# Forget-gate bias rows kept on chip and broadcast by matmul; half of the last head pair's probability transposes moved from DMA to TensorE

A Trainium2 kernel in Tile, reviewed for correctness before it was run.

## The reference

~~~python
import jax, jax.numpy as jnp
from jax import lax
import numpy as np
D_MODEL = 1024
BATCH = 1
SEQ = 2048
DEPTH = 1
PLE_DIM = 256
D_MIX = D_MODEL
FOX_HEADS = 8
FOX_HEAD_DIM = 64
FOX_WIDTH = FOX_HEADS * FOX_HEAD_DIM
MLSTM_HEADS = 4
MLSTM_HEAD_DIM = 128
MLSTM_WIDTH = MLSTM_HEADS * MLSTM_HEAD_DIM
CONV_WIDTH = 4
D_FF = 4 * D_MODEL
Q_BLOCK = 128
CHUNK = 128
EPS = 1e-6
IN_SIZES = (FOX_WIDTH, FOX_WIDTH, FOX_WIDTH, FOX_HEADS,
            MLSTM_WIDTH, MLSTM_WIDTH, MLSTM_WIDTH, MLSTM_HEADS, MLSTM_HEADS, MLSTM_WIDTH)
IN_COLS = int(sum(IN_SIZES))
IN_SPLITS = tuple(int(s) for s in np.cumsum(IN_SIZES)[:-1])
kernel_name = "hymba_fox_mlstm_sqrelu_ple"
def rmsnorm(x, g):
    xf = x.astype(jnp.float32)
    y = xf * lax.rsqrt(jnp.mean(xf * xf, axis=-1, keepdims=True) + EPS)
    return (y * g.astype(jnp.float32)).astype(x.dtype)
def head_rmsnorm(h, g):
    B, S, H, d = h.shape
    hf = h.astype(jnp.float32)
    y = hf * lax.rsqrt(jnp.mean(hf * hf, axis=-1, keepdims=True) + EPS)
    return y.reshape(B, S, H * d) * g.astype(jnp.float32)
def causal_conv(u, w):
    K = w.shape[0]
    S = u.shape[1]
    up = jnp.pad(u, ((0, 0), (K - 1, 0), (0, 0)))
    out = up[:, 0:S] * w[0]
    for j in range(1, K):
        out = out + up[:, j:j + S] * w[j]
    return out
def fox_attention(q, k, v, f_pre):
    B, S, H, d = q.shape
    nb = S // Q_BLOCK
    log_f = jax.nn.log_sigmoid(f_pre.astype(jnp.float32))
    c = jnp.cumsum(log_f, axis=1).transpose(0, 2, 1)
    kh = k.transpose(0, 2, 1, 3)
    vh = v.transpose(0, 2, 1, 3)
    qb = q.reshape(B, nb, Q_BLOCK, H, d).transpose(1, 0, 3, 2, 4)
    cb = c.reshape(B, H, nb, Q_BLOCK).transpose(2, 0, 1, 3)
    kpos = jnp.arange(S)
    scale = d ** -0.5
    def block(args):
        qi, ci, i = args
        s = jnp.einsum('bhqd,bhkd->bhqk', qi, kh).astype(jnp.float32) * scale
        s = s + ci[..., :, None] - c[:, :, None, :]
        qpos = i * Q_BLOCK + jnp.arange(Q_BLOCK)
        s = jnp.where(kpos[None, :] <= qpos[:, None], s, -jnp.inf)
        pr = jax.nn.softmax(s, axis=-1).astype(vh.dtype)
        return jnp.einsum('bhqk,bhkd->bhqd', pr, vh)
    o = lax.map(block, (qb, cb, jnp.arange(nb)))
    return o.transpose(1, 0, 3, 2, 4).reshape(B, S, H, d)
def mlstm_chunkwise(q, k, v, i_pre, f_pre):
    B, S, H, d = q.shape
    L = CHUNK
    nc = S // L
    f32 = jnp.float32
    def to_chunks(a):
        a = a.reshape((B, nc, L, H) + a.shape[3:])
        return jnp.moveaxis(a, (1, 3), (0, 2))
    qc = to_chunks(q.astype(f32))
    kc = to_chunks(k.astype(f32) * (d ** -0.5))
    vc = to_chunks(v.astype(f32))
    ic = to_chunks(i_pre.astype(f32))
    fc = to_chunks(jax.nn.log_sigmoid(f_pre.astype(f32)))
    causal = jnp.tril(jnp.ones((L, L), dtype=bool))
    def step(carry, xs):
        C, n, m = carry
        qi, ki, vi, ii, fi = xs
        b = jnp.cumsum(fi, axis=-1)
        Dm = b[..., :, None] - b[..., None, :] + ii[..., None, :]
        Dm = jnp.where(causal, Dm, -jnp.inf)
        inter = b + m[..., None]
        mt = jnp.maximum(inter, jnp.max(Dm, axis=-1))
        w_inter = jnp.exp(inter - mt)
        w_intra = jnp.exp(Dm - mt[..., None])
        sqk = jnp.einsum('bhtd,bhsd->bhts', qi, ki) * w_intra
        num = (w_inter[..., None] * jnp.einsum('bhtd,bhde->bhte', qi, C)
               + jnp.einsum('bhts,bhse->bhte', sqk, vi))
        den = w_inter * jnp.einsum('bhtd,bhd->bht', qi, n) + jnp.sum(sqk, axis=-1)
        h = num / jnp.maximum(jnp.abs(den), jnp.exp(-mt))[..., None]
        bL = b[..., -1]
        g = bL[..., None] - b + ii
        m_new = jnp.maximum(bL + m, jnp.max(g, axis=-1))
        decay = jnp.exp(bL + m - m_new)
        wk = jnp.exp(g - m_new[..., None])[..., None] * ki
        C_new = decay[..., None, None] * C + jnp.einsum('bhsd,bhse->bhde', wk, vi)
        n_new = decay[..., None] * n + jnp.sum(wk, axis=2)
        return (C_new, n_new, m_new), h
    init = (jnp.zeros((B, H, d, d), f32), jnp.zeros((B, H, d), f32), jnp.zeros((B, H), f32))
    _, hs = lax.scan(step, init, (qc, kc, vc, ic, fc))
    hs = jnp.moveaxis(hs, (0, 2), (1, 3)).reshape(B, S, H, d)
    return hs
def setup_inputs(seed: int = 0) -> dict:
    key = jax.random.key(seed)
    ks = jax.random.split(key, 20)
    f32 = jnp.float32
    nrm = lambda k, shape, s: jax.random.normal(k, shape, f32) * s
    gain = lambda k, shape: 1.0 + 0.02 * jax.random.normal(k, shape, f32)
    return {
        "x": jax.random.normal(ks[0], (BATCH, SEQ, D_MODEL), f32),
        "p": jax.random.normal(ks[1], (DEPTH, BATCH, SEQ, PLE_DIM), f32),
        "w_in": nrm(ks[2], (DEPTH, D_MODEL, IN_COLS), D_MODEL ** -0.5),
        "b_fox_f": 3.0 + 0.5 * jax.random.normal(ks[3], (DEPTH, FOX_HEADS), f32),
        "b_mlstm_i": nrm(ks[4], (DEPTH, MLSTM_HEADS), 0.1),
        "b_mlstm_f": jnp.linspace(3.0, 6.0, MLSTM_HEADS, dtype=f32)[None, :]
                     + 0.1 * jax.random.normal(ks[5], (DEPTH, MLSTM_HEADS), f32),
        "w_conv": nrm(ks[6], (DEPTH, CONV_WIDTH, 2 * MLSTM_WIDTH), CONV_WIDTH ** -0.5),
        "g_mix": gain(ks[7], (DEPTH, D_MODEL)),
        "g_fox_out": gain(ks[8], (DEPTH, FOX_WIDTH)),
        "g_mlstm_out": gain(ks[9], (DEPTH, MLSTM_WIDTH)),
        "w_out": nrm(ks[10], (DEPTH, D_MIX, D_MODEL), D_MIX ** -0.5),
        "g_mlp": gain(ks[11], (DEPTH, D_MODEL)),
        "w_up": nrm(ks[12], (DEPTH, D_MODEL, D_FF), D_MODEL ** -0.5),
        "w_down": nrm(ks[13], (DEPTH, D_FF, D_MODEL), D_FF ** -0.5),
        "w_ple": nrm(ks[14], (DEPTH, PLE_DIM, D_MODEL), PLE_DIM ** -0.5),
        "g_ple": gain(ks[15], (DEPTH, D_MODEL)),
        "w_ple_gate": nrm(ks[16], (DEPTH, D_MODEL, D_MODEL), D_MODEL ** -0.5),
        "g_final": gain(ks[17], (D_MODEL,)),
    }
def reference(x, p, w_in, b_fox_f, b_mlstm_i, b_mlstm_f, w_conv, g_mix, g_fox_out,
              g_mlstm_out, w_out, g_mlp, w_up, w_down, w_ple, g_ple, w_ple_gate, g_final):
    B, S, _ = x.shape
    for i in range(DEPTH):
        h = rmsnorm(x, g_mix[i])
        z = h @ w_in[i]
        (fq, fk, fv, ff, mq, mk, mv, mi, mf, mo) = jnp.split(z, IN_SPLITS, axis=-1)
        fox = fox_attention(fq.reshape(B, S, FOX_HEADS, FOX_HEAD_DIM),
                            fk.reshape(B, S, FOX_HEADS, FOX_HEAD_DIM),
                            fv.reshape(B, S, FOX_HEADS, FOX_HEAD_DIM),
                            ff + b_fox_f[i])
        fox_out = head_rmsnorm(fox, g_fox_out[i])
        qk = jax.nn.silu(causal_conv(jnp.concatenate([mq, mk], axis=-1), w_conv[i]))
        mq_c, mk_c = jnp.split(qk, 2, axis=-1)
        ml = mlstm_chunkwise(mq_c.reshape(B, S, MLSTM_HEADS, MLSTM_HEAD_DIM),
                             mk_c.reshape(B, S, MLSTM_HEADS, MLSTM_HEAD_DIM),
                             mv.reshape(B, S, MLSTM_HEADS, MLSTM_HEAD_DIM),
                             mi + b_mlstm_i[i], mf + b_mlstm_f[i])
        ml_out = head_rmsnorm(ml, g_mlstm_out[i]) * jax.nn.sigmoid(mo.astype(jnp.float32))
        mix = jnp.concatenate([fox_out, ml_out], axis=-1).astype(x.dtype)
        x = x + mix @ w_out[i]
        hm = rmsnorm(x, g_mlp[i])
        x = x + jnp.square(jax.nn.relu(hm @ w_up[i])) @ w_down[i]
        gate = jax.nn.sigmoid(rmsnorm(x, g_ple[i]) @ w_ple_gate[i])
        x = x + gate * (p[i] @ w_ple[i])
    return rmsnorm(x, g_final)
_first_inputs = setup_inputs
def setup_inputs(seed=0):
    import zlib
    import numpy as np
    out = dict(_first_inputs(seed))
    spreads = {}
    factors = {'b_mlstm_i': 8.0,
     'g_mix': 2.721,
     'g_fox_out': 5.182,
     'g_mlstm_out': 8.0,
     'g_mlp': 3.679,
     'g_ple': 8.0,
     'g_final': 2.86}
    for name, (base, spread) in spreads.items():
        noise = np.random.default_rng([zlib.crc32(name.encode()), seed]).standard_normal(out[name].shape)
        drawn = base * np.exp(spread * noise) if base else spread * noise
        out[name] = __import__('jax').numpy.asarray(drawn.astype(out[name].dtype))
    for name, factor in factors.items():
        out[name] = (out[name] * factor).astype(out[name].dtype)
    return out
_drawn_inputs = setup_inputs
def setup_inputs(seed=0):
    import zlib
    import numpy as np
    out = dict(_drawn_inputs(seed))
    spreads = {}
    factors = {'b_mlstm_i': 200.0,
     'g_fox_out': 43.836,
     'g_mlstm_out': 64.902,
     'g_ple': 200.0,
     'g_final': 23.256,
     'g_mlp': 3.66,
     'w_ple_gate': 22.864,
     'p': 8.0,
     'w_ple': 8.0}
    for name, (base, spread) in spreads.items():
        noise = np.random.default_rng([zlib.crc32(name.encode()), seed]).standard_normal(out[name].shape)
        drawn = base * np.exp(spread * noise) if base else spread * noise
        out[name] = __import__('jax').numpy.asarray(drawn.astype(out[name].dtype))
    for name, factor in factors.items():
        out[name] = (out[name] * factor).astype(out[name].dtype)
    return out
~~~

## The kernel before

This version passed the check below.

Parts that the change does not touch are left out, as marked.

~~~python
from contextlib import ExitStack
import concourse.bass as bass
import concourse.bass_isa as bass_isa
import concourse.tile as tile
from concourse import mybir
from concourse.masks import make_identity
from concourse._compat import with_exitstack
F32 = mybir.dt.float32
F16 = mybir.dt.float16
BF16 = mybir.dt.bfloat16
I32 = mybir.dt.int32
AF = mybir.ActivationFunctionType
ALU = mybir.AluOpType
AX = mybir.AxisListType
PSUM = bass.MemoryType.PSUM
DRAM = bass.MemoryType.DRAM
P = 128
D = 1024
S = 2048
KT = D // P
NT = S // P
G = 4
GT = S // G
FH = 8
FD = 64
MH = 4
MD = 128
FF = 4096
PD = 256
EPS = 1e-6
YS = 2.0 ** 10
ZB = 4
SB = 3
RC = 2.0
SPB = 4
TOT = 60.0
LK = 3
DM = 8
LAG = 3
PHB = 4
PTB = 3
PD_ = 3
FE = 16.0
FT = 55.0
LN_P = 15 * 0.6931471805599453
FQ, FK, FV, FFG = 0, 512, 1024, 1536
MQ, MK, MV, MI, MF, MO = 1544, 2056, 2568, 3080, 3084, 3088
@with_exitstack
def hybrid_layer(ctx, tc, x, p, w_in, b_fox_f, b_mlstm_i, b_mlstm_f, w_conv, g_mix,
# ... lines 50 to 52 left out
    V, A, T, PE, SP = nc.vector, nc.scalar, nc.gpsimd, nc.tensor, nc.sync
# ... lines 54 to 62 left out
    const = ctx.enter_context(tc.tile_pool(name="const", bufs=1))
    small = ctx.enter_context(tc.tile_pool(name="small", bufs=2))
    wst = ctx.enter_context(tc.tile_pool(name="wst", bufs=1))
    whl = ctx.enter_context(tc.tile_pool(name="whl", bufs=2))
    tp = ctx.enter_context(tc.tile_pool(name="tp", bufs=4))
    dr = ctx.enter_context(tc.tile_pool(name="dr", bufs=1, space=DRAM))
    psz = ctx.enter_context(tc.tile_pool(name="psz", bufs=ZB, space=PSUM))
    def phase(name, bufs, space=None):
        kw = dict(space=space) if space is not None else dict(side="right")
        return tc.tile_pool(name=name, bufs=bufs, reuse_waits="tile", **kw)
    ident = const.tile([P, P], F32, name="ident")
    make_identity(nc, ident)
    mneg = const.tile([P, P], F32, name="mneg")
# ... lines 76 to 78 left out
    identb = const.tile([P, P], BF16, name="identb")
    V.tensor_copy(identb, ident)
    fneg = const.tile([P, P], BF16, name="fneg")
# ... lines 82 to 84 left out
    def rstd_of(v, w, name, c=1.0):
        r = small.tile([P, w], F32, tag="r_r%d" % w, name=name + "_r")
        t = small.tile([P, w], F32, tag="r_t%d" % w, name=name + "_t")
# ... lines 88 to 95 left out
    def pow2_scale(mx, npart, name):
        al = small.tile([P, npart], F32, tag="w_al%d" % npart, name=name + "_al")
        T.partition_all_reduce(al, mx, P, bass_isa.ReduceOp.max)
        V.tensor_scalar_max(al, al, 2.0 ** -30)
        pw = small.tile([P, npart], F32, tag="w_pw%d" % npart, name=name + "_pw", bufs=6)
        V.tensor_scalar(pw.bitcast(I32), al.bitcast(I32), 0x7F800000, None, op0=ALU.bitwise_and)
        sc = small.tile([P, npart], F32, tag="w_sc%d" % npart, name=name + "_sc")
# ... lines 103 to 105 left out
    def w_load(w, cols, name, pool=None, k0=0, kn=KT):
        st = (pool or wst).tile([P, kn, len(cols), cols[0][1]], F32, tag="st",
# ... lines 108 to 113 left out
    def prep_w(w, cols, g, name, st=None, k0=0, kn=KT, hl=None):
# ... lines 115 to 118 left out
        mx = small.tile([P, KT, npart], F32, tag="w_mx%d" % npart, name=name + "_mx")[:, 0:kn]
# ... lines 120 to 122 left out
        mp = small.tile([P, npart], F32, tag="w_mp%d" % npart, name=name + "_mp")
# ... lines 124 to 126 left out
        gs = small.tile([P, KT, npart], F32, tag="w_gs%d" % npart, name=name + "_gs")[:, 0:kn]
# ... lines 128 to 130 left out
        if hl is None:
            hl = whl.tile([P, 2, kn, npart * wd], F16, tag="hl" if big else "hlg",
                          name=name + "_hl", bufs=2 if big else 1)
        sf = st.rearrange("p k n w -> p k (n w)")
        A.copy(hl[:, 0], sf)
        V.tensor_sub(hl[:, 1], sf, hl[:, 0])
        return hl, pw
    def prep_rows(w, r0, name, pool):
        st = wst.tile([P, 2, D], F32, tag="st", name=name + "_st", bufs=1)
        SP.dma_start(out=st, in_=w[r0:r0 + 256, :].rearrange("(k p) n -> p k n", p=P))
        mx = small.tile([P, 1], F32, tag="w_mp1", name=name + "_mx")
        V.tensor_reduce(mx, st, axis=AX.XY, op=ALU.max, apply_absolute_value=True)
        pw, sc = pow2_scale(mx, 1, name)
        hl = pool.tile([P, 2, 2, D], F16, tag="hl", name=name + "_hl")
        A.activation(hl[:, 0], st, AF.Copy, scale=sc)
        V.scalar_tensor_tensor(hl[:, 1], st, sc, hl[:, 0], ALU.mult, ALU.subtract)
        return hl, pw
    def scaled(pw, c, name, npart=2):
        r = small.tile([P, npart], F32, tag="inv%d" % npart, name=name, bufs=6)
        V.tensor_scalar_mul(r, pw, c)
        return r
    PASSES = ((0, 0), (0, 1), (1, 0))
    def sumsq(pool, acc, src, name):
        jk = pool.tile([P, GT], F32, tag="r", name=name, bufs=3)
        A.activation(jk[:, 0:src.shape[-1]], src, AF.Square, accum_out=acc)
    def norm_T(pool, yp, g, xs, nm, ss=None):
        yt = tp.tile([P, 2, KT, GT], F16, tag="T", name=f"{nm}t{g}")
        if ss is None:
            ss = small.tile([P, 4, 2], F32, tag="x_ss", name=f"{nm}ss{g}")
            for t in range(4):
                for i in range(2):
                    sumsq(pool, ss[:, t, i:i + 1], xs[t][:, i * GT:(i + 1) * GT],
                          f"{nm}jk{g}_{t}_{i}")
        sv = small.tile([P, 4], F32, tag="x_sv", name=f"{nm}sv{g}")
# ... lines 165 to 167 left out
        for t in range(4):
            if t % 2 == 0:
                y2 = yp.tile([P, 2, 2, D], F16, tag="hl", name=f"{nm}y{g}_{t}")
            yy = y2[:, t % 2]
            A.activation(yy[:, 0], xs[t], AF.Copy, scale=rs[:, t:t + 1])
            V.scalar_tensor_tensor(yy[:, 1], xs[t], rs[:, t:t + 1], yy[:, 0],
                                   ALU.mult, ALU.subtract)
            SP.dma_start_transpose(
                out=yt.rearrange("p a k s -> p (a k) s")[:, :, t * P:(t + 1) * P],
                in_=yy.rearrange("p a d -> p (a d)"))
        return yt[:, 0], yt[:, 1]
    qk_cols = [[(MQ + h * MD, MD), (MK + h * MD, MD)] for h in range(MH)]
    vo_cols = [[(MV + h * MD, MD), (MO + h * MD, MD)] for h in range(MH)]
    yT = []
    sl = ctx.enter_context(phase("sl", 1))
    with phase("p0", 2) as p0:
        xs = []
        def x_load(n):
            for t in range(len(xs), len(xs) + n):
                xt = p0.tile([P, D], F32, tag="x", name=f"x_{t}", bufs=8)
                SP.dma_start(out=xt, in_=x[t * P:(t + 1) * P, :])
                xs.append(xt)
        def x_norm(g):
            yT.append(norm_T(p0, p0, g, xs[4 * g:4 * g + 4], "y"))
        x_load(4)
        grow = p0.tile([64, P], F32, name="grow", bufs=1)
# ... lines 194 to 199 left out
        gps = psz.tile([P, 512], F32, tag="z", name="gps")
        PE.transpose(out=gps[:, 0:64], in_=grow, identity=ident[0:64, 0:64])
        gt = const.tile([P, 64], F32, name="gt")
        V.tensor_copy(gt, gps[:, 0:64])
        g_mix_t, g_out_t, g_mlp_t, g_ple_t = (gt[:, 8 * i:8 * i + 8] for i in range(4))
        wc = gt[:, 32:64].rearrange("p (j k) -> p j k", j=4)
        brow = const.tile([P, 16], F32, name="brow")
        A.dma_start(out=brow[:, 0:8], in_=b_fox_f[0].partition_broadcast(P))
        A.dma_start(out=brow[:, 8:12], in_=b_mlstm_f[0].partition_broadcast(P))
        A.dma_start(out=brow[:, 12:16], in_=b_mlstm_i[0].partition_broadcast(P))
        st_qk = w_load(w_in, qk_cols[0], "wqk0", p0)
        x_load(4)
# ... lines 212 to 220 left out
    def z_feature(hl, m, g, name):
        ps = psz.tile([P, GT], F32, tag="z", name=name)
        i = 0
        for kt in range(KT):
            for a, b in PASSES:
                PE.matmul(ps, lhsT=hl[:, a, kt, m * P:(m + 1) * P], rhs=yT[g][b][:, kt, :],
                          start=i == 0, stop=i == 3 * KT - 1)
                i += 1
        return ps
    def z_token(hl, t, name, n=256):
        ps = psz.tile([P, GT], F32, tag="z", name=name)
        g, o = t // 4, (t % 4) * P
        i = 0
        for kt in range(KT):
            for a, b in PASSES:
                PE.matmul(ps[:, 0:n], lhsT=yT[g][b][:, kt, o:o + P], rhs=hl[:, a, kt, 0:n],
                          start=i == 0, stop=i == 3 * KT - 1)
                i += 1
        return ps
    crow = dr.tile([P, P], F32, name="crow")
    mrow = dr.tile([64, P], F32, name="mrow")
    mixd = dr.tile([KT, P, 2, S], F16, name="mixd")
    pled = dr.tile([S, D], F32, name="pled")
    wod = dr.tile([S, D], F32, name="wod")
    class Carve:
        def __init__(self, tiles):
            self.tiles, self.at = list(tiles), 0
        def tile(self, shape, dt, name):
# ... lines 249 to 251 left out
            if self.at + n > self.tiles[0].shape[-1]:
                self.tiles.pop(0)
                self.at = 0
            r = self.tiles[0][0:shape[0], self.at:self.at + n]
            self.at += n
            if len(shape) == 3:
                r = r.rearrange("p (a b) -> p a b", a=shape[1])
            return r
    def gates(gp, gpp):
        ones = gp.tile([P, P], F32, name="ones")
        V.memset(ones, 1.0)
        tri = gp.tile([P, P], F32, name="tri")
# ... lines 264 to 267 left out
        gz = gpp.tile([P, NT, 16], F32, tag="m", name="gz")
        for t in range(NT):
            g, o = t // 4, (t % 4) * P
            i = 0
            for kt in range(KT):
                for a, b in PASSES:
                    PE.matmul(gz[:, t, :], lhsT=yT[g][b][:, kt, o:o + P], rhs=hlg[:, a, kt, :],
                              start=i == 0, stop=i == 3 * KT - 1)
                    i += 1
        gl = gp.tile([P, NT, 16], F32, name="gl")
        V.tensor_mul(gl.rearrange("p t (n w) -> p t n w", n=2),
                     gz.rearrange("p t (n w) -> p t n w", n=2),
                     invg.unsqueeze(1).unsqueeze(3).to_broadcast([P, NT, 2, 8]))
        lx = gp.tile([P, NT, 12], F32, name="lx")
        V.tensor_add(lx[:, :, 0:8], gl[:, :, 0:8],
                     brow[:, 0:8].unsqueeze(1).to_broadcast([P, NT, 8]))
        V.tensor_add(lx[:, :, 8:12], gl[:, :, 12:16],
                     brow[:, 8:12].unsqueeze(1).to_broadcast([P, NT, 4]))
        gi = gp.tile([P, NT, 4], F32, name="gi")
        V.tensor_add(gi, gl[:, :, 8:12], brow[:, 12:16].unsqueeze(1).to_broadcast([P, NT, 4]))
        lxf = lx.rearrange("p t n -> p (t n)")
        na = gp.tile([P, NT * 12], F32, name="na")
        V.scalar_tensor_tensor(na, lxf, -1.0, lxf, ALU.mult, ALU.min)
        e0 = gp.tile([P, NT * 12], F32, name="e0")
        A.activation(e0, na, AF.Exp)
        e1 = gp.tile([P, NT * 12], F32, name="e1")
# ... lines 294 to 300 left out
        z2 = gp.tile([P, NT * 12], F32, name="z2")
# ... lines 302 to 307 left out
        lf = gp.tile([P, NT * 12], F32, name="lf")
        V.scalar_tensor_tensor(lf, e1, -2.0, lxf, ALU.mult, ALU.add)
        cps = gpp.tile([P, 2, 256], F32, tag="m", name="cps")
        PE.matmul(cps[:, 0, 0:NT * 12], lhsT=tri, rhs=lf, start=True, stop=True)
        PE.matmul(cps[:, 1, 0:NT * 12], lhsT=ones, rhs=lf, start=True, stop=True)
        bl = gp.tile([P, NT, 12], F32, name="bl")
        V.tensor_copy(bl, cps[:, 0, 0:NT * 12].rearrange("p (t n) -> p t n", n=12))
        tot = gp.tile([P, NT, 12], F32, name="tot")
        V.tensor_copy(tot, cps[:, 1, 0:NT * 12].rearrange("p (t n) -> p t n", n=12))
        tf = gp.tile([P, FH, NT], F32, name="tf")
        V.tensor_copy(tf, tot[:, :, 0:8].rearrange("p t n -> p n t"))
        keep = gp.tile([P, FH, NT], F32, name="keep")
        V.memset(keep, 1.0)
        V.memset(keep[:, :, 0:1], 0.0)
        cs = gp.tile([P, FH, NT], F32, name="cs")
        V.tensor_tensor_scan(cs.rearrange("p n t -> p (n t)"), keep.rearrange("p n t -> p (n t)"),
                             tf.rearrange("p n t -> p (n t)"), 0.0, ALU.mult, ALU.add)
        V.tensor_sub(cs, cs, tf)
        cf = gp.tile([P, FH, NT], F32, name="cf")
        V.tensor_add(cf, cs, bl[:, :, 0:8].rearrange("p t n -> p n t"))
        tps = gpp.tile([P, 512], F32, tag="m", name="tps")
        PE.transpose(out=tps[:, 0:P], in_=cf.rearrange("p n t -> p (n t)"), identity=ident)
        crs = gp.tile([P, P], F32, name="crs")
        V.tensor_copy(crs, tps[:, 0:P])
        SP.dma_start(out=crow, in_=crs)
        bm = bl[:, :, 8:12]
        V.tensor_sub(a_s, gi, bm)
        am = gp.tile([P, NT, MH], F32, name="am")
        T.partition_all_reduce(am.rearrange("p t n -> p (t n)"),
                               a_s.rearrange("p t n -> p (t n)"), P, bass_isa.ReduceOp.max)
        mnew = gp.tile([P, NT, MH], F32, name="mnew")
# ... lines 339 to 341 left out
        mpv = gp.tile([P, NT, MH], F32, name="mpv")
        V.memset(mpv[:, 0, :], 0.0)
        V.tensor_copy(mpv[:, 1:NT, :], mnew[:, 0:NT - 1, :])
        ml = gp.tile([P, NT, MH], F32, name="ml")
        V.tensor_max(ml, mpv, am)
        tps2 = gpp.tile([P, 512], F32, tag="m", name="tps2")
        PE.transpose(out=tps2[0:64, 0:P], in_=a_s.rearrange("p t n -> p (t n)"), identity=ident)
        PE.transpose(out=tps2[0:64, P:2 * P], in_=mpv.rearrange("p t n -> p (t n)"),
                     identity=ident)
        at = gp.tile([64, P], F32, name="at")
        V.tensor_copy(at, tps2[0:64, 0:P])
        cm = gp.tile([64, P], F32, name="cm")
        V.tensor_tensor_scan(cm, at, at, -1e38, ALU.max, ALU.max)
        V.tensor_max(cm, cm, tps2[0:64, P:2 * P])
        tps3 = gpp.tile([P, 512], F32, tag="m", name="tps3")
        PE.transpose(out=tps3[:, 0:64], in_=cm, identity=ident[0:64, 0:64])
        mt = gp.tile([P, NT, MH], F32, name="mt")
        V.tensor_copy(mt, tps3[:, 0:64].rearrange("p (t n) -> p t n", n=MH))
        V.tensor_scalar_mul(cm, cm, -1.0)
        SP.dma_start(out=mrow, in_=cm)
        V.tensor_sub(w_int, mpv, mt)
        A.activation(w_int, w_int, AF.Exp)
# ... lines 364 to 372 left out
    def ml_z(h, mq):
        if h == 0:
            (hq, pwq), (hv, pwv) = w_qk0, w_vo0
        else:
            hq, pwq = prep_w(w_in, qk_cols[h], g_mix_t, f"wqk{h}")
            hv, pwv = prep_w(w_in, vo_cols[h], g_mix_t, f"wvo{h}")
        invq = scaled(pwq, 2.0 ** -24, f"invqk{h}")
        invv = scaled(pwv, 2.0 ** -24, f"invvo{h}")
        for k in ((1, 0) if h == 0 else () if h == 1 else (h,)):
            vog[k] = (sl.tile([P, NT, MD + 1], F32, tag=f"va{k % 2}", name=f"va{k}", bufs=1),
                      sl.tile([P, NT, MD], F32, tag=f"og{k % 2}", name=f"og{k}", bufs=1))
# ... lines 384 to 386 left out
        for m in range(2):
            u = sl.tile([P, S + 3], F32, tag="u", name=f"u{h}_{m}", bufs=2)
            V.memset(u[:, 0:3], 0.0)
            us.append(u)
        def zqk(g):
            for m in range(2):
                ps = z_feature(hq, m, g, f"zqk{h}_{m}_{g}")
                A.activation(us[m][:, 3 + g * GT:3 + (g + 1) * GT], ps, AF.Copy,
                             scale=invq[:, m:m + 1])
        def zvo(g):
            for t in range(4 * g, 4 * g + 4):
                ps = z_token(hv, t, f"zvo{h}_{t}")
                A.activation(va[:, t, 0:MD], ps[:, 0:MD], AF.Copy, scale=invv[:, 0:1])
                V.tensor_scalar(og[:, t, :], ps[:, MD:2 * MD], invv[:, 1:2], None, op0=ALU.mult)
        if h == 0:
            for g in range(G):
                zqk(g)
                zvo(g)
        else:
            for g in range(G):
                zqk(g)
        qk = []
        for m in range(2):
            o = mq.tile([P, S], F32, tag="qk", name=f"qk{h}_{m}", bufs=4)
            u = us[m]
            ci = m * MH + h
            V.tensor_scalar(o, u[:, 0:S], wc[:, 0, ci:ci + 1], None, op0=ALU.mult)
            for j in range(1, 4):
                V.scalar_tensor_tensor(o, u[:, j:j + S], wc[:, j, ci:ci + 1], o,
# ... lines 416 to 418 left out
        if h > 0:
            for g in range(G):
                zvo(g)
        return qk, va, og
    with phase("mq", 1) as mq, phase("mbig", 1) as mb, phase("mc", 2) as mc, \
            phase("mps", 8 - ZB, PSUM) as mpp:
        w_int, w_k, dec, em, a_s = (mc.tile([P, NT, MH], F32, name=n, bufs=1)
                                    for n in ("w_int", "w_k", "dec", "em", "a_s"))
        z0 = ml_z(0, mq)
        gates(Carve([mb.tile([P, 2064], F32, tag="num", name="scr0", bufs=1),
                     mb.tile([P, 2048], F32, tag="w", name="scr1", bufs=1)]), mpp)
        for h in range(MH):
            (q, k), va, og = z0 if h == 0 else ml_z(h, mq)
            wt = mb.tile([P, NT, P], F32, tag="w", name=f"wt{h}", bufs=1)
            SP.dma_start(out=wt, in_=mrow.rearrange("(t n) s -> n t s", n=MH)[h]
                         .partition_broadcast(P))
            V.tensor_add(wt, wt, mneg.unsqueeze(1).to_broadcast([P, NT, P]))
            num = mb.tile([P, NT, MD + 1], F32, tag="num", name=f"num{h}", bufs=1)
            cst = None
            ss = mc.tile([P, NT], F32, tag="ss", name=f"mss{h}")
            for c in range(NT):
                cc = slice(c * P, (c + 1) * P)
                A.activation(wt[:, c, :], wt[:, c, :], AF.Exp, bias=a_s[:, c, h:h + 1])
                sps = mpp.tile([P, 512], F32, tag="m", name=f"s{h}_{c}")
# ... lines 443 to 445 left out
                nps = mpp.tile([P, 512], F32, tag="m", name=f"n{h}_{c}")
                PE.matmul(nps[:, 0:MD + 1], lhsT=wt[:, c, :], rhs=va[:, c, :], start=True,
                          stop=True)
                if c:
                    ips = mpp.tile([P, 512], F32, tag="m", name=f"i{h}_{c}")
# ... lines 451 to 456 left out
                jk = mc.tile([P, P], F32, tag="jk", name=f"mjk{h}_{c}")
# ... lines 458 to 460 left out
                kps = mpp.tile([P, 512], F32, tag="m", name=f"k{h}_{c}")
                PE.transpose(out=kps[:, 0:P], in_=k[:, cc], identity=ident)
                kw = mc.tile([P, P], F32, tag="kw", name=f"kw{h}_{c}")
                A.activation(kw, kps[:, 0:P], AF.Copy, scale=w_k[:, c, h:h + 1])
                cps = mpp.tile([P, 512], F32, tag="m", name=f"c{h}_{c}")
                PE.matmul(cps[:, 0:MD + 1], lhsT=kw, rhs=va[:, c, :], start=True, stop=True)
                cn = mc.tile([P, MD + 1], F32, tag="cst", name=f"cst{h}_{c}")
# ... lines 468 to 474 left out
            rd = mc.tile([P, NT], F32, tag="rd", name=f"mrd{h}")
# ... lines 476 to 483 left out
            mh = mb.tile([P, 2, NT, MD], F16, tag="w", name=f"mh{h}", bufs=1)
# ... lines 485 to 489 left out
            for i in range(2):
                mT = mb.tile([P, S], F16, tag="mT", name=f"mT{h}_{i}", bufs=2)
# ... lines 492 to 495 left out
    def ple_w():
        hl = whl.tile([P, 2, 2, D], F16, tag="hl", name="wple_hl")
        pwp = small.tile([P, 2], F32, tag="wple", name="wple_pw", bufs=1)
        st = fst[0][:, 0:1024].rearrange("p (k n) -> p k n", k=2)
        for i in range(2):
            cs = slice(i * 512, (i + 1) * 512)
            SP.dma_start(out=st, in_=w_ple[:, cs].rearrange("(k p) n -> p k n", p=P))
            mx = small.tile([P, 1], F32, tag="w_mp1", name=f"wple{i}_mx")
# ... lines 504 to 510 left out
    def ple_parts(sp, t0, t1):
        wp, pwp = wple[0]
        def pre(t):
            pin = sp[:, 512 * (t % 2):512 * (t % 2) + 512].bitcast(F32)
            SP.dma_start(out=pin, in_=p[t * P:(t + 1) * P, :])
            pm = small.tile([P, 1], F32, tag="p_pm", name=f"pm{t}", bufs=6)
# ... lines 517 to 520 left out
            psc = small.tile([P, 1], F32, tag="p_sc", name=f"psc{t}", bufs=6)
            V.reciprocal(psc, pm)
            V.tensor_scalar_mul(psc, psc, 2.0 ** 14)
            pe = small.tile([P, 2], F32, tag="p_pe", name=f"pe{t}", bufs=6)
# ... lines 525 to 528 left out
            return ph, pe
        def trans(ph, pe):
            pT = sp[:, 1536:2048].rearrange("p (a k s) -> p a k s", a=2, k=2)
            SP.dma_start_transpose(out=pT.rearrange("p a k s -> p (a k) s"),
                                   in_=ph.rearrange("p a d -> p (a d)"))
            return pT, pe
        def token(pT, pe, t):
            for hf in range(2):
                hs = slice(hf * 512, (hf + 1) * 512)
                ps = psz.tile([P, GT], F32, tag="z", name=f"pp{t}_{hf}")
# ... lines 539 to 554 left out
    DONE = {3: 3, 4: 0, 7: 2, 8: 1}
    GD = (3, 0, 2, 1)
    TD = tuple(4 * g + i for g in GD for i in (3, 2, 1, 0))
# ... lines 558 to 570 left out
    def wo_parts(evac):
        for b in range(2):
            for t in TD:
                yield 2
                ps = psz.tile([P, GT], F32, tag="z", name=f"om{b}_{t}")
# ... lines 576 to 580 left out
    def late_parts():
        spare = sl.tile([P, 4128], F16, tag="va0", name="spare", bufs=1)
# ... lines 583 to 589 left out
    QS = 2.0 ** -20
    NP = FH // 2
# ... lines 592 to 618 left out
    def fox_z(j, box):
        if j == 0:
            fhl[0] = whl.tile([P, 2, 2, KT, P], F16, tag="hl", name="fox_hl")
            fst[0] = wst.tile([P, 2 * D], F32, tag="st", name="fox_st")
        def prep(c0, i, nm):
            cols = [(c0 + j * P, P)]
            st = fst[0][:, 0:D].rearrange("p (k c n) -> p k c n", k=KT, c=1)
            SP.dma_start(out=st[:, :, 0, :],
                         in_=w_in[:, cols[0][0]:cols[0][0] + P].rearrange("(k p) n -> p k n", p=P))
            return prep_w(w_in, cols, g_mix_t, f"{nm}{j}", st=st, hl=fhl[0][:, i])
        hq, pwq = prep(FQ, 0, "wfq")
        hv, pwv = prep(FV, 1, "wfv")
        iv = small.tile([P, 2], F32, tag="iv", name=f"iv{j}")
# ... lines 632 to 634 left out
        def vtile(k):
            vts[k] = sl.tile([P, NT, 2, 129], F16, tag=f"va{k % 2}", name=f"vt{k}", bufs=1)
        Q = sl.tile([P, 2, S], F16, tag=f"og{j % 2}", name=f"Q{j}", bufs=1)
        if j == 0:
            fk[0] = sl.tile([P, 2, S], F16, tag="u", name="K", bufs=2)
            fk[1] = sl.tile([P, 2, S], F16, tag="u", name="KL", bufs=2)
            T.memset(fk[1][64:128, 0], 0.0)
            T.memset(fk[1][0:64, 1], 0.0)
        K, KLA, KLB = fk[0], fk[1][:, 0], fk[1][:, 1]
        QA, QB, KA, KB = Q[:, 0], Q[:, 1], K[:, 0], K[:, 1]
        vtile(j)
        for g in range(G):
            yield 4
            gs = slice(g * GT, (g + 1) * GT)
            ps = z_feature(hq, 0, g, f"zfq{j}_{g}")
            A.activation(QA[0:64, gs], ps[0:64], AF.Copy, scale=QS)
            A.activation(QB[64:128, gs], ps[64:128], AF.Copy, scale=QS)
            defer(lambda ps=ps, gs=gs: (
                V.scalar_tensor_tensor(QA[64:128, gs], ps[0:64], QS, QA[0:64, gs],
# ... lines 654 to 657 left out
        fs = small.tile([P, 3], F32, tag="fs", name=f"fs{j}")
        V.tensor_mul(fs[:, 0:1], pwq, pwk)
        V.tensor_scalar_mul(fs[:, 0:1], fs[:, 0:1], 2.0 ** -11)
        V.tensor_scalar_mul(fs[:, 1:2], fs[:, 0:1], -1.0)
        V.reciprocal(fs[:, 2:3], fs[:, 1:2])
        vt = vts[j]
        V.memset(vt[:, :, :, 0:1], 1.0)
        for t in range(NT):
            yield 1
            ps = z_token(hv, t, f"zv{j}_{t}", P)
            src = ps[:, 0:P].rearrange("p (h d) -> p h d", h=2)
            A.activation(vt[:, t, :, 1:65], src, AF.Copy, scale=QS)
            defer(lambda t=t, src=src: V.scalar_tensor_tensor(
                vt[:, t, :, 65:129], src, QS, vt[:, t, :, 1:65], ALU.mult, ALU.subtract))
        for g in range(G):
            yield 4
            gs = slice(g * GT, (g + 1) * GT)
            ps = z_feature(hk, 0, g, f"zfk{j}_{g}")
            A.activation(KA[0:64, gs], ps[0:64], AF.Copy, scale=QS)
            defer(lambda ps=ps, gs=gs: (
                V.scalar_tensor_tensor(KLA[0:64, gs], ps[0:64], QS, KA[0:64, gs],
                                       ALU.mult, ALU.subtract),
                V.tensor_copy(KA[64:128, gs], KA[0:64, gs])))
            second.append((KB, KLB, ps, gs))
        box.append((fs, iv, vt, ((QA, KA, KLA), (QB, KB, KLB))))
    cnt = [0]
    ROWS = ((15,),) + tuple((14 - i, i) for i in range(7)) + ((7,),)
    def fox_rows(fl, fpp, h, rows, bias, fs, qkl):
# ... lines 686 to 688 left out
        st = [fl.tile([P, 1024], F32, tag="sp", name=f"sp{tag}_{u}", bufs=SPB)
              for u in range(nu)]
        at = 0
        for r, i in enumerate(rows):
            qs = slice(i * P, (i + 1) * P)
            mx, kb, parts = None, 0, []
            while kb <= i:
                u, o = divmod(at + kb, 8)
                n = min(4, 8 - o, 8 - kb % 8, i + 1 - kb)
                ps = fpp.tile([P, 512], F32, tag="s", name=f"s{tag}_{r}_{kb}", bufs=SB)
                ks = slice(kb * P, (kb + n) * P)
                PE.matmul(ps[:, 0:n * P], lhsT=Qt[:, qs], rhs=Kt[:, ks], start=True, stop=False)
                diag = kb + n > i
                PE.matmul(ps[:, 0:n * P], lhsT=Qt[:, qs], rhs=KL[:, ks], start=False,
                          stop=not diag)
                if diag:
                    PE.matmul(ps[:, (n - 1) * P:n * P], lhsT=identb, rhs=fneg, start=False,
                              stop=True)
                m = fl.tile([P, 1], F32, tag="mx", name=f"mx{tag}_{r}_{kb}", bufs=8)
                V.tensor_tensor_reduce(out=st[u][:, o * P:(o + n) * P], in0=ps[:, 0:n * P],
                                       in1=bias[kb // 8][:, kb % 8 * P:(kb % 8 + n) * P],
                                       scale=1.0, scalar=-3.0e38 if mx is None else mx,
                                       op0=ALU.add, op1=ALU.max, accum_out=m)
                mx = m
                if parts and parts[-1][0] == u:
                    parts[-1][2] = o + n
                else:
                    parts.append([u, o, o + n])
                kb += n
            at += i + 1
            nb = fl.tile([P, 1], F32, tag="nb", name=f"nb{tag}_{r}", bufs=8)
            V.tensor_scalar(nb, mx, fs[:, 1:2], LN_P, op0=ALU.mult, op1=ALU.add)
            for u, o0, o1 in parts:
                sl_ = st[u][:, o0 * P:o1 * P]
                A.activation(sl_, sl_, AF.Exp, bias=nb, scale=fs[:, 0:1])
        pts = []
        for u in range(nu):
            ph = fl.tile([P, 2048], F16, tag="ph", name=f"ph{tag}_{u}", bufs=PHB)
            cnt[0] += 1
            A.copy(ph[:, 0:1024], st[u])
            eng = V if cnt[0] % DM == 3 else T
            eng.tensor_sub(ph[:, 1024:2048], st[u], ph[:, 0:1024])
            pt = fl.tile([P, 16, P], F16, tag="pt", name=f"pt{tag}_{u}", bufs=PTB)
            SP.dma_start_transpose(out=pt, in_=ph)
            pts.append(pt)
        return pts
    def fox_av(fl, fpp, h, rows, pts, vt, ogs):
        if not avt:
            avt.append(fpp.tile([P, 2, 2, P], F32, name="av", bufs=1))
        slot[0] ^= 1
        aps = avt[0][:, slot[0]]
        at = 0
        for r, i in enumerate(rows):
            ar = aps[:, r, 0:65]
            for kb in range(i + 1):
                pt, o = pts[(at + kb) // 8], (at + kb) % 8
                vs = vt[:, kb, (h % 2), :]
                PE.matmul(ar, lhsT=pt[:, o, :], rhs=vs[:, 0:65], start=kb == 0, stop=False)
                PE.matmul(ar[:, 1:65], lhsT=pt[:, o, :], rhs=vs[:, 65:129], start=False,
                          stop=False, skip_group_check=True)
                PE.matmul(ar, lhsT=pt[:, 8 + o, :], rhs=vs[:, 0:65], start=False, stop=kb == i)
            at += i + 1
        for r, i in enumerate(rows):
            V.tensor_copy(ogs[i // 4][:, i % 4, h % 2, :], aps[:, r, 0:65])
    posts, avq, loads, avt, slot = [], [], [], [], [0]
    def drain(n):
        while sum(e[0] for e in avq) > n or (avq and not avq[0][0]):
            e = avq.pop(0)
            if e[0]:
                fox_av(*e[1:])
            else:
                posts.append([PD_, *e[1:]])
    def mix_load(lo, hi):
        for g in GD:
            if lo:
                mt_ = tp.tile([P, 2, KT, GT], F16, tag="T", name=f"mix{g}")
                mg[g] = mt_[:, 0], mt_[:, 1]
            gs = slice(g * GT, (g + 1) * GT)
            for a in range(2):
                SP.dma_start(out=mg[g][a][:, lo:hi, :],
                             in_=mixd[lo:hi, :, a, gs].rearrange("k p s -> p k s"))
                yield
    def late(all_=False):
        for e in posts:
            e[0] -= 1
        while posts and (all_ or posts[0][0] <= 0):
            fox_post(*posts.pop(0)[1:])
    def fox_attn(fl, fpp, j, z, fill):
        fs, iv, vt, qkls = z
        ogs = {}
        for hh in range(2):
            h = 2 * j + hh
            bias = {}
            for sg in (1, 0):
                b = fl.tile([P, 1024], F32, tag="bias", name=f"bias{h}_{sg}", bufs=2)
                SP.dma_start(out=b.rearrange("p (t s) -> p t s", s=P),
                             in_=crow[h * NT + 8 * sg:h * NT + 8 * sg + 8, :]
                             .partition_broadcast(P))
                V.tensor_scalar(b, b, fs[:, 2:3], None, op0=ALU.mult)
                bias[sg] = b
            for k, rows in enumerate(ROWS):
                pts = fox_rows(fl, fpp, h, rows, bias, fs, qkls[hh])
                for i in rows:
                    if hh == 0 and i // 4 not in ogs:
                        ogs[i // 4] = fl.tile([P, 4, 2, FD + 1], F32, tag="og",
                                              name=f"og{j}_{i // 4}", bufs=4)
                fill(sum(rows) + len(rows) + RC)
                avq.append((1, fl, fpp, h, rows, pts, vt, ogs))
                if hh == 1 and k in DONE:
                    g = DONE[k]
                    avq.append((0, fl, j, g, ogs[g], iv))
                drain(LAG)
                late()
                if h == FH - 2 and k == LK:
                    loads.append(mix_load(0, NP - 1))
                if loads:
                    next(loads[0], None)
        if j == NP - 1:
            for _ in loads[0]:
# ... lines 808 to 812 left out
            fill(1e9)
            late(all_=True)
    def fox_post(fl, j, g, og_, iv):
        of = og_.rearrange("p q h d -> p (q h) d")
        lw, og = of[:, :, 0], of[:, :, 1:FD + 1]
        sq = fl.tile([P, 2048], F16, tag="ph", name=f"psq{j}_{g}", bufs=PHB)
        sq = sq[:, 0:1024].bitcast(F32).rearrange("p (q d) -> p q d", d=FD)
        T.tensor_mul(sq, og, og)
        ss = fl.tile([P, 8], F32, tag="ss", name=f"fss{j}_{g}", bufs=2)
        V.tensor_reduce(ss, sq, axis=AX.X, op=ALU.add)
        el = fl.tile([P, 8], F32, tag="el", name=f"fel{j}_{g}", bufs=2)
        V.scalar_tensor_tensor(el, lw, EPS, lw, ALU.mult, ALU.mult)
        V.scalar_tensor_tensor(ss, ss, iv[:, 1:2], el, ALU.mult, ALU.add)
        rr = rstd_of(ss, 8, f"frr{j}_{g}", YS)
        V.tensor_scalar(rr, rr, iv[:, 0:1], None, op0=ALU.mult)
        V.tensor_mul(og, og, rr.unsqueeze(2).to_broadcast([P, 8, FD]))
        po = fl.tile([P, 2048], F16, tag="ph", name=f"po{j}_{g}", bufs=PHB)
        mh = po[:, 0:1024].rearrange("p (a s) -> p a s", a=2)
        mq = mh.rearrange("p a (q d) -> p a q d", d=FD)
        A.copy(mq[:, 0], og)
        V.tensor_sub(mq[:, 1], og, mq[:, 0])
        if j < NP - 1:
            mT = po[:, 1024:2048].rearrange("p (t s) -> p t s", s=P)
            SP.dma_start_transpose(out=mT, in_=mh.rearrange("p a s -> p (a s)"))
            SP.dma_start(out=mixd[j][:, :, g * GT:(g + 1) * GT],
                         in_=mT.rearrange("p (a t) s -> p a (t s)", a=2))
        else:
            for a in range(2):
                SP.dma_start_transpose(
                    out=mg[g][a][:, j, :].rearrange("p (t s) -> p t s", s=P), in_=mh[:, a])
    box = []
# ... lines 844 to 846 left out
    with phase("fl", 2) as fl, phase("fps", 2, PSUM) as fpp:
        def filler(parts, total):
            parts = iter(parts)
            st = [0.0, next(parts, None)]
            def fill(n):
                flush()
                st[0] += n * total / (272.0 + 18 * RC)
                while st[1] is not None and st[0] >= st[1]:
                    st[0] -= st[1]
                    st[1] = next(parts, None)
            return fill
        for j in range(NP):
            nxt = []
            if j < NP - 1:
                if j == 0:
                    plsp[0] = fl.tile([P, S], F16, name="plsp", bufs=1)
                    ple_w()
                fill = filler(pair_parts(j, nxt), TOT)
            else:
                for _ in mix_load(NP, KT):
                    pass
                fill = filler(late_parts(), FT)
            fox_attn(fl, fpp, j, box[0], fill)
            fill(1e9)
            second_keys()
# ... lines 872 to 877 left out
    for k, tag in enumerate(("og0", "u", "u", "og1", "va0", "va1", "", "")):
        if tag:
            xx = sl.tile([P, 2, D], F32, tag=tag, name=f"x1_{k}", bufs=2 if tag == "u" else 1)
        else:
            xx = xp.tile([P, 2, D], F32, name=f"x1_{k}")
        for i in range(2):
            t = TD[2 * k + i]
            x1[t] = xx[:, i]
            SP.dma_start(out=x1[t], in_=x[t * P:(t + 1) * P, :])
    def mm_token(ps, aT, t, hl):
        o = (t % 4) * P
        i = 0
        for kt in range(KT):
            for wa, ya in PASSES:
                PE.matmul(ps, lhsT=aT[t // 4][ya][:, kt, o:o + P], rhs=hl[:, wa, kt, :],
                          start=i == 0, stop=i == 3 * KT - 1)
                i += 1
    y1T = {}
    ss1 = mm.tile([P, G, 4, 2], F32, name="ss1", bufs=1)
    ss2 = mm.tile([P, G, 4, 2], F32, name="ss2", bufs=1)
    ss3 = mm.tile([P, NT, 2], F32, name="ss3", bufs=1)
    gw = {}
    def gate_w(b):
        hl = None
        if b > 1:
            hl = wh2.tile([P, 2, KT, 256], F16, tag="hl", name=f"wpg{b}_hl")
        hl, pw = prep_w(w_ple_gate, [(b * 256, 256)], g_ple_t, f"wpg{b}", hl=hl)
        gw[b] = hl, scaled(pw, 2.0 ** -24, f"invg{b}", 1)
    RS = 2.0 ** -28
    y2T = {}
    NB = FF // 256
    def mlp_up(jb, g, wu):
        hid = mm.tile([P, 2, 2, GT], F16, tag="hid", name=f"hid{jb}_{g}")
        for m in range(2):
            ps = psz.tile([P, GT], F32, tag="z", name=f"h{jb}_{g}_{m}")
# ... lines 913 to 918 left out
            r = mm.tile([P, GT], F32, tag="r", name=f"r{jb}_{g}_{m}", bufs=3)
            A.activation(r, ps, AF.Relu, scale=RS)
            r2 = mm.tile([P, GT], F32, tag="r", name=f"r2{jb}_{g}_{m}", bufs=3)
# ... lines 922 to 925 left out
    def mlp_down(jb, g, hid, wd, fac):
        for t in range(3, -1, -1):
            for hf in range(2):
                ps = mmp.tile([P, 512], F32, tag="d", name=f"d{jb}_{g}_{t}_{hf}")
# ... lines 930 to 942 left out
    def mlp_w(jb):
        wu, pwu = prep_w(w_up, [(jb * 256, 256)], g_mlp_t, f"wu{jb}")
        wd, pwd = prep_rows(w_down, jb * 256, f"wd{jb}", wh2)
        fac = small.tile([P, 1], F32, tag="fac", name=f"fac{jb}", bufs=3)
# ... lines 947 to 965 left out
    for b in range(2):
        for t in TD:
            ps = mmp.tile([P, 512], F32, tag="d", name=f"o{b}_{t}")
# ... lines 969 to 972 left out
            if b == 0:
                for c in range(2):
                    cs = slice(c * 512, (c + 1) * 512)
                    e = mm.tile([P, GT], F32, tag="e", name=f"wos{c}_{t}", bufs=5)
# ... lines 977 to 985 left out
    gfin = mm.tile([P, D], F32, tag="hid", name="gfin")
    SP.dma_start(out=gfin, in_=g_final.partition_broadcast(P))
    def finish(ts):
        t0, n = ts
        fs = small.tile([P, n], F32, tag="f_ss%d" % n, name=f"fss_{t0}")
# ... lines 991 to 999 left out
    def gate_end(c, t, ps):
        cs = slice(c * GT, (c + 1) * GT)
        emb = mm.tile([P, GT], F32, tag="e", name=f"emb{c}_{t}", bufs=5)
        SP.dma_start(out=emb, in_=pled[t * P:(t + 1) * P, cs])
        gate = mm.tile([P, GT], F32, tag="e", name=f"gate{c}_{t}", bufs=5)
# ... lines 1005 to 1010 left out
    for c in range(2):
        held = {}
        for n, t in enumerate(TD):
            if c == 0 and n < 4:
                if n == 0:
                    for u in TD[:4]:
                        held[u] = mmp.tile([P, 512], F32, tag="d", name=f"pg{c}_{u}")
                        gate_mm(c, u, 0, held[u])
                ps = held[t]
            else:
                ps = mmp.tile([P, 512], F32, tag="d", name=f"pg{c}_{t}")
# ... lines 1022 to 1031 left out
_INS = ['x', 'p', 'w_in', 'b_fox_f', 'b_mlstm_i', 'b_mlstm_f', 'w_conv', 'g_mix', 'g_fox_out',
        'g_mlstm_out', 'w_out', 'g_mlp', 'w_up', 'w_down', 'w_ple', 'g_ple', 'w_ple_gate',
        'g_final']
_OUTS = [((1, S, D), 'float32')]
def kernel(**inputs):
# ... lines 1037 to 1041 left out
    for name in _INS:
        a = _np.ascontiguousarray(inputs[name])
        arrays[f"in_{name}_dram"] = a
        args.append(nc.dram_tensor(f"in_{name}_dram", a.shape, mybir.dt.from_np(a.dtype),
                                   kind="ExternalInput").ap())
    for i, (shape, dtype) in enumerate(_OUTS):
        dt = mybir.dt.from_np(_np.dtype(dtype))
        args.append(nc.dram_tensor(f"out_{i}_dram", shape, dt, kind="ExternalOutput").ap())
# ... lines 1050 to 1054 left out
~~~

## The change

The cumulative forget-gate table `crs` stays in SBUF instead of going through the DRAM tensor `crow`. Each bias row is spread over all partitions by a matmul against a broadcast identity column, then scaled on ScalarE as it leaves PSUM. For heads 6 and 7, the second 1024-column unit of each row group is transposed on TensorE through `psz` just before its attention-value product. Both steps take traffic and latency off the SP DMA queue, which the tail of the attention phase waits on.

~~~diff
--- before.py
+++ after.py
@@ -236,9 +236,11 @@
                 PE.matmul(ps[:, 0:n], lhsT=yT[g][b][:, kt, o:o + P], rhs=hl[:, a, kt, 0:n],
                           start=i == 0, stop=i == 3 * KT - 1)
                 i += 1
         return ps
-    crow = dr.tile([P, P], F32, name="crow")
+    crs = const.tile([P, P], F32, name="crs")
+    identh = const.tile([P, P], F16, name="identh")
+    V.tensor_copy(identh, ident)
     mrow = dr.tile([64, P], F32, name="mrow")
     mixd = dr.tile([KT, P, 2, S], F16, name="mixd")
     pled = dr.tile([S, D], F32, name="pled")
     wod = dr.tile([S, D], F32, name="wod")
@@ -326,11 +328,9 @@
         cf = gp.tile([P, FH, NT], F32, name="cf")
         V.tensor_add(cf, cs, bl[:, :, 0:8].rearrange("p t n -> p n t"))
         tps = gpp.tile([P, 512], F32, tag="m", name="tps")
         PE.transpose(out=tps[:, 0:P], in_=cf.rearrange("p n t -> p (n t)"), identity=ident)
-        crs = gp.tile([P, P], F32, name="crs")
         V.tensor_copy(crs, tps[:, 0:P])
-        SP.dma_start(out=crow, in_=crs)
         bm = bl[:, :, 8:12]
         V.tensor_sub(a_s, gi, bm)
         am = gp.tile([P, NT, MH], F32, name="am")
         T.partition_all_reduce(am.rearrange("p t n -> p (t n)"),
@@ -728,11 +728,27 @@
             A.copy(ph[:, 0:1024], st[u])
             eng = V if cnt[0] % DM == 3 else T
             eng.tensor_sub(ph[:, 1024:2048], st[u], ph[:, 0:1024])
             pt = fl.tile([P, 16, P], F16, tag="pt", name=f"pt{tag}_{u}", bufs=PTB)
-            SP.dma_start_transpose(out=pt, in_=ph)
+            if h >= FH - 2 and u == 1:
+                turns[tag] = pt, ph
+            else:
+                SP.dma_start_transpose(out=pt, in_=ph)
             pts.append(pt)
         return pts
+    turns = {}
+    def turn(e):
+        tag = f"{e[3]}_{e[4][0]}" if e[0] else None
+        if tag not in turns:
+            return
+        pt, ph = turns.pop(tag)
+        for a in range(2):
+            ps = psz.tile([P, GT], F32, tag="z", name=f"pt{tag}_{a}").bitcast(F16)
+            for b in range(8):
+                bs = slice(b * P, (b + 1) * P)
+                PE.transpose(out=ps[:, bs], in_=ph[:, a * 1024 + b * P:a * 1024 + b * P + P],
+                             identity=identh)
+            A.copy(pt[:, 8 * a:8 * a + 8].rearrange("p b s -> p (b s)"), ps)
     def fox_av(fl, fpp, h, rows, pts, vt, ogs):
         if not avt:
             avt.append(fpp.tile([P, 2, 2, P], F32, name="av", bufs=1))
         slot[0] ^= 1
@@ -753,8 +769,11 @@
     posts, avq, loads, avt, slot = [], [], [], [], [0]
     def drain(n):
         while sum(e[0] for e in avq) > n or (avq and not avq[0][0]):
             e = avq.pop(0)
+            turn(e)
+            if avq:
+                turn(avq[0])
             if e[0]:
                 fox_av(*e[1:])
             else:
                 posts.append([PD_, *e[1:]])
@@ -780,12 +799,16 @@
             h = 2 * j + hh
             bias = {}
             for sg in (1, 0):
                 b = fl.tile([P, 1024], F32, tag="bias", name=f"bias{h}_{sg}", bufs=2)
-                SP.dma_start(out=b.rearrange("p (t s) -> p t s", s=P),
-                             in_=crow[h * NT + 8 * sg:h * NT + 8 * sg + 8, :]
-                             .partition_broadcast(P))
-                V.tensor_scalar(b, b, fs[:, 2:3], None, op0=ALU.mult)
+                for q in range(2):
+                    ps = fpp.tile([P, 512], F32, tag="s", name=f"cb{h}_{sg}_{q}", bufs=SB)
+                    for t in range(4):
+                        r = h * NT + 8 * sg + 4 * q + t
+                        PE.matmul(ps[:, t * P:(t + 1) * P],
+                                  lhsT=ident[:, r:r + 1].to_broadcast([P, P]), rhs=crs,
+                                  start=True, stop=True)
+                    A.activation(b[:, q * GT:(q + 1) * GT], ps, AF.Copy, scale=fs[:, 2:3])
                 bias[sg] = b
             for k, rows in enumerate(ROWS):
                 pts = fox_rows(fl, fpp, h, rows, bias, fs, qkls[hh])
                 for i in rows:
~~~

## The check

The check is the build for the chip, then a run in the instruction-level simulator with its race detector on. The run must end, and the outputs must be finite and agree with the reference within bounds. The ways it can end:

A. it passes
B. a data race: two accesses to the same memory (SBUF, PSUM or DRAM) that nothing orders, a PSUM bank conflict among them
C. a semaphore race: a wait that different increments can meet, or an increment or clear that is not ordered with a wait and can change what the wait sees
D. deadlock or hang: instructions wait on each other for ever, whether the build finds the cycle, the simulator stops, or the run times out
E. NaN or inf turns up in an output or on the way
F. wrong values: finite, but they differ from the reference by more than the check allows
G. a read of memory that was never written or still holds another tile's data, or an access out of bounds
H. the build refuses the kernel: no space, an operand or instruction that the hardware rules do not allow, or a check of the builder such as low-precision accumulation
I. the chip stops the program with an error

## The review, before the run

**Slots of `pt` (PTB=3), the place most likely to hang.** For h≥6 the u=1 tile is first written in `turn`, so the write order of the tag changes. At the start of h=6, `avq` still holds 5.6, 5.7, a post, 5.8 and a post.
- The pops then give the order (6.0,0), (6.1,0), (6.2,0), (6.0,1), (6.3,0), (6.1,1), (6.4,0), (6.2,1), and so on.
- Three slots are full when (6.0,1) wants one, which looks like a cycle through `fox_av`.
- It is not a cycle. `pts[(at + kb) // 8]` reads unit 0 for the first eight blocks and unit 1 only afterwards. The last accessor of (6.0,0) therefore needs nothing from (6.0,1).
- The first half of av 6.0 frees (6.0,0) for (6.0,1). The second half frees (6.0,1) for (6.3,0), and the pattern repeats.
- Entry 6.8 has one unit, and the hand-over to h=7 also fits in three slots.
- The old version already needed `fox_av` to move ahead of later rows, so no new kind of reordering is required.

**Slots of `ph` (PHB=4).** Before `turn(6.1)` the demand is (6.1,1), (6.2,1), (6.3,0), (6.3,1), which is four. Unit 0 leaves by DMA. The `sq` and `po` tiles of `fox_post` come after that turn, with two u=1 tiles held. This fits.

**PSUM.** `psz` has 4 banks, tag "s" has 3 and `av` has 1, which makes 8, unchanged.
- Each `turn` takes "z" tiles that wait only on a `pt` slot. That slot depends on av matmuls in the `fps` pool, so no loop closes through "z".
- The "cb" tiles share tag "s" and follow the previous head's score tiles in code order. They are held only until `bias` is free.

**Flags.** Four matmuls with `start=True` share one bank. They clear bits and not data, as the Trainium skill page "PSUM — Partial Sum Buffer" states. Each is a complete group, and `gates` already does the same with `cps`.

**Turn bookkeeping.** `turn(e)` runs on every pop before `fox_av`. Post entries map to None and return.
- First rows 15 down to 7 are unique per head.
- The key must equal the omitted definition of `tag` in `fox_rows`; `{h}_{rows[0]}` is the natural form.
- The final drain is also omitted. If it goes through `drain`, every deferred tile is written.

**Layout.** `dma_start_transpose` puts block b of `ph` in `pt[:, b]`. The new loop puts block 8a+b in `pt[:, 8a+b]`, so high and low halves match `pt[:, o]` and `pt[:, 8 + o]`. u=1 exists only for 16-block groups, so all 1024 columns are written.

**Dtypes.** The F16 transpose output has the input dtype. Eight runs of 128 F16 fill exactly 2 KiB, aligned and of unit step, which the same PSUM page requires for two-byte transposes. ScalarE may read F16 from PSUM.

**Bias values.** `lhsT[k,m]=ident[k,r]` selects row r. The index `h*NT + 8*sg + 4*q + t` matches `cf` as "(n t)". One times a value plus zeros is exact, and all 128 rows of `crs` are written. `fs[:, 2:3]` is a power of two, so scaling on ScalarE changes nothing.

**Ordering.** `crs` is written once in `gates` and lives in `const`. Tile sees every access, and the DRAM round trip is gone.

**SBUF, least trusted.** `const` grows by 512+256 = 768 bytes per partition. A count of the attention phase:
- `tp` 65,536; `whl` 16,896; `wst` 8,192; `const` 1,856; `small` about 3,500; `sl` about 49,300.
- `fl` about 66,300: sp 16,384, ph 16,384, pt 12,288, bias 8,192, og 8,320, plsp 4,096, and small tags.

That is about 211,600 of about 212,800 usable bytes (about 208 KiB, as on the "SBUF — State Buffer" page). Some 1,200 bytes remain, so 768 should fit, but omitted small tiles could eat the margin.

A smaller doubt is that the PSUM tile name `pt{tag}_{a}` repeats the SBUF tile name `pt{tag}_{u}`. Names are labels and the pools differ.

A 67%, B 1%, C 1%, D 8%, E 1%, F 4%, G 3%, H 14%, I 1%.

Forecast: A.

## The result

The version passed the check. It also gave the right result on a Trainium2 chip.

## Why

**The `pt` slots (PTB=3).** `if h >= FH - 2 and u == 1:` delays the first write of each second unit to `turn`.
- Counted from the pops, the first writes at head 6 run (6.0,0), (6.1,0), (6.2,0), (6.0,1), (6.3,0), (6.1,1). Here 6.k is row group k of head 6.
- In code order the three unit-0 writes come first and fill the slots. Then comes the waiter, the copy of `turn` into (6.0,1). The matmuls of `fox_av` that release (6.0,0) come later.
- They can still go first. `pts[(at + kb) // 8]` rises steadily, so (6.0,0) is finished with before (6.0,1) is needed.
- Its slot goes to (6.0,1), whose slot in turn goes to (6.3,0). Then (6.1,0) makes room for (6.1,1) in the same way.

The version before also needed matmuls moved ahead. With LAG at 3, rows 6.0 to 6.3 wrote eight `pt` tiles before `fox_av` of 6.0 in the code.

Two slips would have closed a cycle by count (not run).
- A `fox_av` that went over all blocks once per pass would read (6.0,0) again after (6.0,1). Then (6.0,1) could never get a slot.
- With PTB=2, (6.2,0) takes the slot that (6.0,0) frees, and (6.0,1) finds both held. Their readers follow `fox_av` of 6.0, because `avt[0]` is one tile in one bank.

**The `ph` slots (PHB=4).** Just before `turn` of 6.1 the demand is (6.1,1), (6.2,1), (6.3,0), (6.3,1), which is four. The only slots that the transposes that free (6.1,1) wait for are "z" banks. The next `fox_post` asks for `sq` and `po` after that point in the code. The one before it, for the post of 5.4, stands after rows 6.0, when (6.0,1) is the one delayed tile.

**Every delayed tile is written.** Each of heads 6 and 7 has eight row groups of 16 blocks and one of 8, so 16 delayed tiles in all. `turn(e)` stands before `fox_av(*e[1:])` on every pop. A key unlike the `tag` of `fox_rows` would have left them unwritten while `fox_av` reads them, and such a kernel does not pass the check. The pass therefore speaks for the omitted definition of `tag` and for the final drain.

**Layout of the transposes.** Block 8a+b of `ph` goes to `pt[:, 8a+b]`, as the DMA form did. Hence `pt[:, o]` and `pt[:, 8 + o]` keep their meaning. Eight aligned F16 runs of 128 fill one 2 KiB bank, so every pair of elements falls in one aligned word. Runs of odd length or a stepped output can land at other addresses or zero the half-word after the last element.

**The bias rows.** `ident[:, r:r + 1].to_broadcast([P, P])` picks row r of `crs` for all output partitions, and r matches the order "n t" of `cf`. Four groups with `start=True` share a bank, but each is complete in one matmul, and clearing bits leaves data alone. Had the groups been open together over several matmuls, the later start would have turned an add into an overwrite.

`crs` had to leave the carved scratch. That scratch uses the tags "num" and "w", which the mLSTM heads take again, while the fox heads read `crs` later. In `const` it is never reused.

**Not settled.** The SBUF sum rests partly on lines left out; the build shows only that 768 more bytes fit. The pass shows the outputs within bounds, not that an fp32 matmul by one is exact bit for bit. No time was given, so any gain from taking work off the SP queue is open.

## On a chip

Transposes can corrupt each other silently, which a skill page reports for two streams in flight at once; all DMA transposes printed here issue from SP, so one stream, by the code. The right result on a Trainium2 chip supports this, but it is not said how many runs there were, and nothing shown covers other timings.

## The review in hindsight

The forecast was right. The deciding step was the `pt` count: "The last accessor of (6.0,0) therefore needs nothing from (6.0,1)." It looked at the read order inside `fox_av`, where a mere count of slots would have suggested a deadlock.

One claim goes beyond the evidence: "One times a value plus zeros is exact" is stated without support for fp32 matmuls, and a pass within bounds does not prove it.

The largest single doubt, 14% on the build for SBUF space, came from a sum with about 1,200 bytes left over and some tiles omitted. That was fair to hold open, and the build closed it. The review did not say why `crs` must live outside the carved scratch, which is a real lifetime point of the change.

## What to carry to other kernels

When a tile's first write is moved to a later point, list the new order of first writes for its tag and compare it with the order of last reads, slot by slot. A slot count that looks short need not be a deadlock: check whether the holder's last read needs the waiter, and also which tile is next in the tag's order for the slot that it frees. When a DRAM copy is dropped for a tile that stays on chip, check that its memory is not shared with a tag that is used again before the last read. For two-byte PE transposes into PSUM, check that the runs are even, unit-step and start on 4-byte boundaries.
